# A change to a kernel

A Trainium2 kernel in Tile. Each change is traced through the code before it is run; then its result is given, and at the end why.

## The inputs

From the reference program:

~~~python
D_MODEL = 1024
BATCH = 1
SEQ = 256
DEPTH = 2
N_A_LAYERS = DEPTH // 2
N_B_LAYERS = DEPTH - N_A_LAYERS
A_CHUNK = 128
A_GROUPS = 8
A_WIDTH = 2 * D_MODEL
A_GROUP_DIM = A_WIDTH // A_GROUPS
B_HEADS = 16
B_HEAD_DIM = D_MODEL // B_HEADS
B_BLOCK = 256
B_TOPK = 3
B_QCHUNK = 32
N_EXPERTS = 64
TOP_K = 8
N_GROUPS = 8
TOPK_GROUPS = 4
EXPERT_DIM = 256
SHARED_DIM = 256
ROUTED_SCALE = 2.5
MOE_ROW_BLOCK = 128
RMS_EPS = 1e-6
LN_EPS = 1e-5
NEG_INF = -1e30
DEPTH_2 = 4
N_MIXERS = 3
BLOCK = 128
ROPE_THETA = 10000.0
NORM_EPS = 1e-6
A_HEADS = 8
A_HEAD_DIM = D_MODEL // (2 * A_HEADS)
A_V_DIM = 2 * A_HEAD_DIM
A_IN = 4 * A_HEADS * A_HEAD_DIM + A_HEADS * A_V_DIM
B_HEAD_DIM_2 = D_MODEL // B_HEADS
B_IN = 3 * B_HEADS * B_HEAD_DIM_2
C_HEADS = 16
C_KV_HEADS = 2
C_GROUP = C_HEADS // C_KV_HEADS
C_HEAD_DIM = 64
WINDOW = 128
C_IN = (C_HEADS + 2 * C_KV_HEADS) * C_HEAD_DIM
ROPE_DIM = 64
FFN_HIDDEN = -(-8 * D_MODEL // (3 * 256)) * 256
N_A = (DEPTH_2 + 2) // 3
def setup_inputs(seed=0):
    out = dict(first_inputs(seed))
    for name, value in second_inputs(seed + 1).items():
        if name != "x":
            out[name + "_2"] = value
    return out
def setup_inputs(seed=0):
    import zlib
    import numpy as np
    out = dict(_drawn_inputs(seed))
    spreads = {}
    factors = {'norm_mix': 6.261,
     'a_b_in': 4.754,
     'a_ln_g': 8.0,
     'a_ln_b': 8.0,
     'a_b_s': 5.034,
     'kv_norm': 8.0,
     'kv_ada_b': 2.694,
     'c_sinks_2': 4.524,
     'norm_ffn': 5.451,
     'moe_bias': 4.111}
    for name, (base, spread) in spreads.items():
        noise = np.random.default_rng([zlib.crc32(name.encode()), seed]).standard_normal(out[name].shape)
        drawn = base * np.exp(spread * noise) if base else spread * noise
        out[name] = __import__('jax').numpy.asarray(drawn.astype(out[name].dtype))
    for name, factor in factors.items():
        out[name] = (out[name] * factor).astype(out[name].dtype)
    return out
~~~

## The kernel

This version passes the check below. Parts that the changes do not touch are left out, as marked.

~~~python
import math
from contextlib import ExitStack
import concourse.bass as bass
import concourse.tile as tile
from concourse import mybir
from numpy import float32 as np_f32
F32 = mybir.dt.float32
F32R = mybir.dt.float32r
BF16 = mybir.dt.bfloat16
I32 = mybir.dt.int32
AF = mybir.ActivationFunctionType
OP = mybir.AluOpType
AX = mybir.AxisListType
D = 1024
S = 256
NE = 64
RMS_EPS = 1e-6
# ... lines 18 to 42 stand in the diff
        self.upto = upto
        e = ctx.enter_context
        self.cst = e(tc.tile_pool(name="cst", bufs=1))
        self.ring = e(tc.tile_pool(name="ring", bufs=RINGN))
        self.sm = e(tc.tile_pool(name="sm", bufs=24))
# ... lines 48 to 50 left out
    def phase(self, tags, banks, small=False):
        self.stack.close()
        self.ps = self.stack.enter_context(self.tc.tile_pool(name="ps", bufs=1, space=bass.MemoryType.PSUM,
                                                             reuse_waits="tile"))
        self.banks = banks
        self.pp = self.stack.enter_context(self.tc.tile_pool(name="pp", bufs=1, reuse_waits="tile"))
        self.rp = self.stack.enter_context(self.tc.tile_pool(name="rp", bufs=1, reuse_waits="tile")) if small else None
        self.tags = tags
        self.nload = 0
    def T(self, tag, shape, dt=F32):
        return self.pp.tile([128] + list(shape), dt, name=tag, tag=tag, bufs=self.tags[tag])
    def ts(self, n, p=128, dt=F32):
        return self.sm.tile([p, n], dt, name="sm", tag="sm", padded_shape=[128, 8])
    def col(self):
        return self.colp.tile([128, 8], F32, name="col", tag="col")
    def pw(self, tag, shape=(512,)):
        return self.ps.tile([128] + list(shape), F32, name=tag, tag=tag, bufs=self.banks[tag])
    def consts(self):
        nc, c = self.nc, self.cst
        it = self.T("a1", [128], I32)
        nc.gpsimd.iota(it, pattern=[[1, 128]], base=0, channel_multiplier=-1)
        self.ident = c.tile([128, 128], F32, name="ident")
        nc.vector.tensor_scalar(self.ident, it, 0.0, None, op0=OP.is_equal)
        self.gt = c.tile([128, 128], F32, name="gt")
        nc.vector.tensor_scalar(self.gt, it, 0.0, None, op0=OP.is_gt)
        self.le = c.tile([128, 128], F32, name="le")
        nc.vector.tensor_scalar(self.le, it, 0.0, None, op0=OP.is_le)
# ... lines 78 to 91 left out
    def load(self, srcs, shape):
        srcs = srcs if isinstance(srcs, list) else [srcs]
        n = RINGN + self.tags.get("r2", 0)
        self.nload += 1
        if "r2" in self.tags and self.nload % n % 2 == 0:
            t = self.T("r2", shape)
        else:
            t = self.ring.tile([128] + list(shape), F32, name="w", tag="w")
        for j, src in enumerate(srcs):
            self.nc.sync.dma_start(t if len(srcs) == 1 else t[:, j], src)
        return t
    def parts(self, f, h, l):
        self.nc.scalar.copy(h, f)
        self.nc.vector.tensor_sub(l, f, h.bitcast(F32))
    def split(self, w):
        h = self.T("hw", list(w.shape[1:]), F32R)
        l = self.T("lw", list(w.shape[1:]), F32R)
        self.parts(w, h, l)
        return h, l
    def colload(self, src):
        t = self.col()
        self.nc.gpsimd.dma_start(t, src.rearrange("(p k) -> p k", k=8))
        return t
    def bc(self, src, n):
        return bass.AP(tensor=src.tensor, offset=src.offset, ap=[[0, 128], [1, n]])
    def row(self, tag, src, n):
        t = self.T(tag, [n])
        self.nc.gpsimd.dma_start(t, self.bc(src, n))
        return t
    def rstd(self, srcs, n, eps):
# ... lines 122 to 129 left out
        else:
            nc.vector.tensor_scalar(a, ss, eps, None, op0=OP.add)
        nc.gpsimd.tensor_tensor(r, a, self.mhalf[:, 0:1], op=OP.pow)
        return r
    def norm_row(self, x):
        r = self.rstd([x], D, RMS_EPS)
# ... lines 136 to 162 stand in the diff
        nc = self.nc
        nc.tensor.matmul(out, wa[0], xa[0], start=start, stop=False)
        nc.tensor.matmul(out, wa[0], xa[1], start=False, stop=False)
        nc.tensor.matmul(out, wa[1], xa[0], start=False, stop=stop)
    def units_of(self, w, c0, n):
        wv = w.rearrange("(p k) n -> p k n", k=8)
        kn = 2048 // n
        return [self.load(wv[:, kn * j:kn * j + kn, c0:c0 + n], [kn, n]) for j in range(8 // kn)]
    def proj_rows(self, h, units, n, tag="A"):
        ws = [self.split(u) for u in units]
        kn = 8 // len(units)
        ps = [self.pw(tag), self.pw(tag)]
        for t in range(2):
            for k in range(8):
                hw, lw = ws[k // kn]
                if len(hw.shape) == 4:
                    wk = hw[:, :, k % kn, :], lw[:, :, k % kn, :]
                    o = ps[t][:, 0:n].rearrange("p (a b) -> p a b", a=2)
                else:
                    wk = hw[:, k % kn, :], lw[:, k % kn, :]
                    o = ps[t][:, 0:n]
                self.mm3(o, (h[t][0][:, k], h[t][1][:, k]), wk, k == 0, k == 7)
        return ps
    def out_unit(self, w, u):
        return self.load(w.rearrange("(m p) n -> p m n", p=128)[:, 2 * u:2 * u + 2], [2, D])
    def acc_units(self, accs, items, first, last):
        nc = self.nc
        items = [(a, self.split(u)) for a, u in items]
        for t in range(2):
            tk = slice(t * 128, t * 128 + 128)
            for n, (a, w) in enumerate(items):
                for m in range(2):
                    st = first and n == 0 and m == 0
                    sp = last and n == len(items) - 1 and m == 1
                    for (x, y, s0, s1) in ((0, 0, st, False), (0, 1, False, False), (1, 0, False, sp)):
                        for half in range(2):
# ... lines 199 to 205 stand in the diff
        nc.scalar.dma_start(cc, self.i["c"][0].rearrange("(p k) -> p k", k=8))
        sc = self.col()
        nc.scalar.activation(sc, cc, AF.Silu)
        self.crep = self.cst.tile([128, 8, 32], F32, name="crep")
        nc.vector.tensor_copy(self.crep, sc[:, :, None].to_broadcast([128, 8, 32]))
    def ada_steps(self, w, b, n, kind, res):
        nc = self.nc
        st = {}
        def unit(half, j):
            if half == 0 and j == 0:
# ... lines 216 to 218 left out
                else:
                    st["b"] = self.T("kx", [D])
                    nc.gpsimd.dma_start(st["b"][0:1], b[None, n * D:(n + 1) * D])
                    res["v"] = self.T("gr", [D])
# ... lines 223 to 229 stand in the diff
            if j == 0:
# ... lines 231 to 237 stand in the diff
                    nc.tensor.matmul(q[hp, k:k + 1], row[:, bass.ds(k, 64, step=8)], self.sel[:, 0:1],
                                     start=True, stop=True)
                nc.vector.tensor_add(res["v"][hp], q[hp, 0:8], st["b"][hp])
            else:
                cs = slice(half * 512, half * 512 + 512)
                nc.vector.tensor_add(row[0:1], row[0:1], st["b"][0:1, cs])
                nc.tensor.matmul(q, self.sel, row, start=True, stop=True)
                nc.scalar.copy(res["v"][:, cs], q)
        return [lambda h=h, j=j: unit(h, j) for h in range(2) for j in range(2)]
    def gain(self, g, sc):
# ... lines 248 to 272 stand in the diff
                g = 4 * q + j
# ... lines 274 to 281 stand in the diff
            nc.vector.bn_aggr(mv, st[:, t])
            a, r, nm = self.ts(1), self.ts(1), self.ts(1)
            nc.vector.tensor_scalar(a, mv[:, 1:2], LN_EPS, None, op0=OP.add)
# ... lines 285 to 330 stand in the diff
        for half in range(2):
            cs = slice(512 * half, 512 * half + 512)
            y = self.T("n2", [512])
            nc.vector.tensor_mul(y, accs[t][half], g[:, cs])
            nc.vector.tensor_add(self.x[t][:, cs], self.x[t][:, cs], y)
    def swiglu_full(self, hf, wg, wu, wd, out):
# ... lines 337 to 356 stand in the diff
        rt = {}
        wr = self.T("n2", [8, NE])
# ... lines 359 to 365 stand in the diff
        sc = rp.tile([128, 2, NE], F32, name="sc", tag="sc")
        nc.scalar.activation(sc, ps[:, 0:2], AF.Sigmoid)
        ch = rp.tile([128, 2, NE], F32, name="ch", tag="ch")
        nc.vector.tensor_add(ch, sc, eb[:, None, :].to_broadcast([128, 2, NE]))
# ... lines 370 to 373 left out
        gs = rp.tile([128, 2, 8], F32, name="gs", tag="gs")
        nc.vector.tensor_add(gs.rearrange("p t g -> p (t g)"), m8[:, :, 0], m8[:, :, 1])
        gk = rp.tile([128, 2, 8], F32, name="gk", tag="gk")
# ... lines 377 to 387 left out
        nc.vector.tensor_scalar(pen, gk, 3.5, NEG, op0=OP.is_gt, op1=OP.mult)
        nc.vector.tensor_tensor(ch.rearrange("p t (g e) -> p (t g) e", g=8),
                                ch.rearrange("p t (g e) -> p (t g) e", g=8),
                                pen.rearrange("p t g -> p (t g)")[:, :, None].to_broadcast([128, 16, 8]), op=OP.add)
        msk = rp.tile([128, 2, NE], F32, name="msk", tag="msk")
        for t in range(2):
            t8 = rp.tile([128, 8], F32, name="t8", tag="t8")
# ... lines 395 to 401 stand in the diff
            nc.tensor.matmul(pc[0:NE, 1, 0:1], msk[:, t], self.ones[:, 0:1], start=t == 0, stop=t == 1)
        kr = rp.tile([NE, NE], F32, name="kr", tag="kr")
        nc.vector.scalar_tensor_tensor(kr, pc[0:NE, 0], 64.0, self.io[0:NE, 0:NE], op0=OP.mult, op1=OP.subtract)
        cc = rp.tile([NE, 1], F32, name="cc", tag="cc")
        nc.vector.tensor_copy(cc, pc[0:NE, 1, 0:1])
        kc = rp.tile([NE, 1], F32, name="kc", tag="kc")
        nc.vector.tensor_scalar(kc, cc, 64.0, self.pio[0:NE, 0:1], op0=OP.mult, op1=OP.subtract)
        cmp = rp.tile([NE, NE], F32, name="cmp", tag="cmp")
        rk = rp.tile([NE, 1], F32, name="rk", tag="rk")
# ... lines 411 to 417 stand in the diff
        rt["ids"] = ids
# ... lines 419 to 421 left out
        nc.vector.tensor_reduce(s2, wt, axis=AX.X, op=OP.add)
        nc.vector.reciprocal(s2, s2)
        for t in range(2):
# ... lines 425 to 443 stand in the diff
        pos = rp.tile([128, 2, NE], F32, name="pos", tag="pos")
        nc.vector.scalar_tensor_tensor(pos, pp[:, 0:2], 1.0, mr, op0=OP.add, op1=OP.mult)
        nc.vector.tensor_scalar(pos, pos, -1.0, None, op0=OP.add)
        rt["pos"] = pos
# ... lines 448 to 451 left out
        nc.vector.tensor_copy(rr[:, :, :, 1], wk)
        nc.vector.tensor_sub(rr[:, :, :, 2], wk, rr[:, :, :, 1].bitcast(F32))
        rt["rr"] = rr
        wo = rp.tile([128, 2, NE], F32, name="wo", tag="wo")
        for t in range(2):
# ... lines 457 to 470 stand in the diff
        px = self.ts(1)
        nc.vector.tensor_copy(px[0:NE], p2[0:NE, 0, 0:1])
# ... lines 473 to 479 stand in the diff
        nc.vector.tensor_copy(oid, p3[0:1, 0:2])
        rt["nov"], rt["oid"] = nov, oid
        return rt
    def expert_w(self, li, e):
        i = self.i
        def one(w, kk):
            src = w[li, bass.ds(e, 1)]
            return src.rearrange("o (p k) n -> p (o k) n", k=8) if kk == 8 else \
                src.rearrange("o (m p) n -> p (o m) n", p=128)
        return (lambda: self.load(one(i["moe_w_gate"], 8), [8, 256]),
                lambda: self.load(one(i["moe_w_up"], 8), [8, 256]),
# ... lines 491 to 503 stand in the diff
        P = self.T("n2", [2, S], F32R)
        for b, (r0, cap) in enumerate(groups):
            m = 128 // cap
            for t in range(2):
                nc.vector.tensor_tensor(
                    P[:, t, 128 * b:128 * b + 128].rearrange("p (m c) -> p m c", m=m),
                    self.io[:, None, 0:cap].to_broadcast([128, m, cap]),
# ... lines 511 to 517 stand in the diff
                        nc.tensor.matmul(ps[:, kk, 0:n], x[:, t, bass.ds(k + kk, 128, step=8)], P[:, t, 0:n],
                                         start=t == 0 and q == 0, stop=t == 1 and q == 1)
                nc.scalar.activation(xg[:, k + kk, 0:n], ps[:, kk, 0:n], AF.Identity,
                                     scale=gm[:, k + kk:k + kk + 1], bias=sh[:, k + kk:k + kk + 1])
        return P, xg
    def group(self, li, b, r0, cap, P, xg, y):
        nc, rt = self.nc, self.rt
# ... lines 525 to 529 left out
        wd = [f[2]() for f in w]
# ... lines 531 to 535 left out
        for j in range(m):
            js = slice(j * cap, j * cap + cap)
            nc.vector.tensor_copy(tw[js, 0:3], pa[js, 4 * j:4 * j + 3])
        nc.vector.tensor_scalar(tw[:, 0:1], tw[:, 0:1], -1.0, None, op0=OP.add)
# ... lines 540 to 546 stand in the diff
                    nc.tensor.matmul(gu[j * cap:j * cap + cap, q],
                                     xg[:, k, s0 + j * cap:s0 + j * cap + cap], ww[j][:, k],
                                     start=k == 0, stop=k == 7)
        a = self.T("a1", [256])
        nc.scalar.activation(a, gu[:, 0], AF.Silu)
        nc.vector.tensor_mul(a, a, gu[:, 1])
        pT = self.pw("C", (4, 128))
        for f in range(2):
            nc.tensor.transpose(pT[:, f], a[:, 128 * f:128 * f + 128], self.ident)
        aT = self.T("a1", [2, 128])
        nc.vector.tensor_copy(aT, pT[:, 0:2])
# ... lines 558 to 564 stand in the diff
                    nc.tensor.matmul(py[js], aT[:, f, js], wd[j][:, f, cs], start=f == 0, stop=f == 1)
            nc.scalar.activation(yh[:, cs], py, AF.Copy, scale=tw[:, 3:4])
            nc.vector.scalar_tensor_tensor(yl[:, cs], py, tw[:, 3:4], yh[:, cs].bitcast(F32),
                                           op0=OP.mult, op1=OP.subtract)
# ... lines 569 to 575 stand in the diff
                nc.vector.tensor_add(y[:, t, cs], y[:, t, cs], ps)
    def moe_consts(self):
        nc, c = self.nc, self.cst
# ... lines 579 to 584 left out
        while j < NE:
            n = j
            while n < NE and CAPS[n] == CAPS[j]:
# ... lines 588 to 628 stand in the diff
        with tc.For_i(0, n, 1) as j:
            e = nc.sync.value_load(rt["oid"][0:1, 0, bass.ds(j, 1)], min_val=0, max_val=NE - 1)
            r = nc.vector.value_load(rt["oid"][0:1, 1, bass.ds(j, 1)], min_val=0, max_val=NE - 1)
            wc = self.ts(2)
# ... lines 633 to 639 stand in the diff
        nc.vector.tensor_copy(self.ib, self.ident)
        self.mc = c.tile([128, 128], BF16, name="mc")
        nc.vector.memset(self.mc, 0.0)
        nc.gpsimd.affine_select(self.mc, self.mc, pattern=[[-1, 128]], compare_op=OP.is_ge, fill=NEG,
# ... lines 644 to 654 left out
    def rope_tables(self):
        nc, c = self.nc, self.cst
        pi = c.tile([128, 2], I32, name="posi")
# ... lines 658 to 669 left out
        for off, add in ((0.25, math.pi / 2), (0.0, 0.0)):
# ... lines 671 to 683 left out
        self.rope = c.tile([128, 2, 2, 2, 64], F32, name="rope")
# ... lines 685 to 700 left out
        ps = self.pw("C", (4, 128))
# ... lines 702 to 727 left out
    def softmax(self, c, kT, win, sm, sink=None):
# ... lines 729 to 746 left out
        n2 = nm.rearrange("p (a b) -> p a b", b=2)
# ... lines 748 to 766 left out
        ps = self.pw("C", (4, 128))
# ... lines 768 to 781 left out
    def softmax_pair(self, c, kT, vs, win, out, sink=None):
        nc = self.nc
        sm = self.T("sm", [2, 3, 128])
        su = self.softmax(c, kT, win, sm, sink)
        rs = self.ts(4)
        nc.vector.reciprocal(rs, su)
        for a in range(2):
            nc.vector.tensor_scalar(sm[:, a, 0], sm[:, a, 0], rs[:, 2 * a:2 * a + 1], None, op0=OP.mult)
            nc.vector.tensor_scalar(sm[:, a, 1:3], sm[:, a, 1:3], rs[:, 2 * a + 1:2 * a + 2], None, op0=OP.mult)
        yield
        pts = [self.pT(sm[:, a]) for a in range(2)]
        yield
        self.parts(self.pv_pair(pts, vs), *out)
    def stick_pair(self, c, kT, vs, out):
        nc = self.nc
        st, pts = [], []
# ... lines 798 to 814 left out
        for ps, fl, z, l in st:
# ... lines 816 to 829 left out
        sm = self.T("sm", [2, 3, 128])
# ... lines 831 to 844 left out
        on = self.T("a1", [2, 128])
# ... lines 846 to 856 left out
    def stages(self, cores, n):
        for _ in range(n):
            if self.coming:
                self.under.append(self.coming.pop(0)())
# ... lines 861 to 867 stand in the diff
        step = lambda n: self.stages(None, n)
        for g in range(2):
# ... lines 870 to 884 stand in the diff
    def of_chunk(o, n):
        return o[n // 2][0][:, n % 2], o[n // 2][1][:, n % 2]
    def attn_out(self, o, wo):
        accs = self.accs()
        it = [(tuple(self.of_chunk(o, 2 * u + m) for m in range(2)), self.out_unit(wo, u)) for u in range(4)]
        self.acc_units(accs, it, True, True)
        return accs
# ... lines 892 to 901 stand in the diff
                           lambda c, k, v, o: self.stick_pair(c, k, self.of_pair(v), o))
    def diff(self, h, inst, layer):
        nc, i = self.nc, self.i
        w = i["a_w_in_2"][inst]
        li = 0.8 - 0.6 * math.exp(-0.3 * layer)
# ... lines 907 to 909 left out
        pr = self.T("a1", [2, 64])
        nc.vector.tensor_tensor(pr, l4[:, :, 0], l4[:, :, 1], op=OP.mult)
        nc.vector.tensor_reduce(s, pr, axis=AX.X, op=OP.add)
# ... lines 913 to 927 left out
        ps = self.proj_rows(h, self.units_of(w, 1024, 256), 256)
# ... lines 929 to 944 left out
    def ffn(self, h, li):
# ... lines 946 to 949 left out
        accs, pend = None, []
        for u in range(nu):
            cs = slice(256 * u, 256 * u + 256)
# ... lines 953 to 955 left out
            pt = self.pw("C", (2, 2, 128))
            for t in range(2):
# ... lines 958 to 962 left out
                tk = slice(128 * t, 128 * t + 128)
# ... lines 964 to 971 left out
    def add_normed(self, accs, g, t):
        nc = self.nc
        r = self.rstd(accs[t], D, RMS_EPS)
        for half in range(2):
            cs = slice(512 * half, 512 * half + 512)
            y = self.T("n2", [512])
            nc.vector.scalar_tensor_tensor(y, accs[t][half], r, g[:, cs], op0=OP.mult, op1=OP.mult)
            nc.vector.tensor_add(self.x[t][:, cs], self.x[t][:, cs], y)
# ... lines 980 to 986 stand in the diff
            g = self.colload(ng[li, 2])
            if kind == 0:
                accs = self.diff(h, inst, li)
# ... lines 990 to 992 left out
                accs = self.window(h)
# ... lines 994 to 1000 stand in the diff
            if li < 3:
                g = self.colload(ng[li + 1, 0])
            accs = self.ffn(h, li)
            h = []
# ... lines 1005 to 1011 stand in the diff
        for t in range(2):
            self.nc.sync.dma_start(self.out[0, 128 * t:128 * t + 128], self.x[t])
    def start(self):
        self.x = [self.cst.tile([128, D], F32, name=f"x{t}") for t in range(2)]
        for t in range(2):
            self.nc.sync.dma_start(self.x[t], self.i["x"][0, 128 * t:128 * t + 128])
# ... lines 1018 to 1024 stand in the diff
        R = [[{} for _ in range(6)] for _ in range(2)]
        K = [{}, {}]
# ... lines 1027 to 1075 stand in the diff
            xn = self.norm_row(self.x[t])
            nc.vector.tensor_mul(self.x[t], xn, gf)
# ... lines 1078 to 1107 left out
~~~

## The check

Each version is built for the chip and then run in the instruction-level simulator with its race detector on. The run must end, and the outputs must be finite and agree with the reference within bounds. A version can fail by a data race, a semaphore race, a deadlock, NaN or inf, wrong values, a read of memory that it has not written, or a refusal by the build. The simulator fills memory that was never written with NaN and refuses most reads of bytes that still belong to an earlier tile. Tile gives a tile its slot at its first write; tiles of one tag take their slots in the order in which the code first writes them, while other ready work may be reordered; a deadlock over slots is found when the kernel is built.

## Change 1, to the kernel above

~~~diff
--- before.py
+++ after.py
@@ -18,25 +18,24 @@
 LN_EPS = 1e-5
 NEG = -1e30
 RINGN = 3
-GMLP_TAGS = dict(z8=2, h4=4, ob=6, kx=5, gr=1, n2=4, j=1, a1=4, ar=1, hw=3, lw=3)
+GMLP_TAGS = dict(z8=2, wT=1, uu=2, h4=4, ob=16, kx=5, gr=1, n2=5, j=1, a1=2, ar=1, hw=3, lw=3)
 MOBA_TAGS = dict(h4=8, ob=8, qz=1, kx=3, v=2, gr=1, n2=4, ro=2, sm=2, pt=4, j=1, a1=4, ar=1, hw=3, lw=3)
 TAGS2 = dict(h4=4, ob=8, qz=1, kx=4, v=2, gr=1, n2=4, ro=2, sm=2, pt=4, j=1, a1=4, hw=4, lw=4)
-MOE_TAGS = dict(a8=1, xg=2, x8=2, y8=1, kx=2, gr=2, y4=4, n2=4, a1=6, r2=5, ar=1, j=1)
-ACB = dict(A=4, B=2, C=2)
-MOEP = dict(A=4, B=2, C=2)
+MOE_TAGS = dict(a8=1, xg=2, x8=2, y8=1, kx=2, gr=1, y4=4, n2=4, a1=6, r2=5, ar=1, j=1)
+BANKS1 = dict(A=3, B=2, C=2, E=1)
+BANKS2 = dict(A=4, B=2, C=2)
+BANKSX = dict(G=2, X=2, C=1, Y=2, E=1)
 DENSE = 2
 CLASSES = [(128, 10), (64, 20), (32, 32)]
 CAPS = [S] * DENSE + [c for c, n in CLASSES for _ in range(n)]
 def place_order():
-    r, lists = DENSE, []
+    out = [((r + 0.5) / DENSE, 0, ("full", r)) for r in range(DENSE)]
+    r = DENSE
     for c, n in CLASSES:
         m = 128 // c
-        lists.append([(r + m * j, c) for j in range(n // m)])
+        out += [((j + 0.5) * m / n, m, ("part", r + m * j, c)) for j in range(n // m)]
         r += n
-    out = []
-    for j in range(max(len(x) for x in lists)):
-        out += [x[j] for x in lists if j < len(x)]
-    return out
+    return [x for _, _, x in sorted(out)]
 class Net:
     def __init__(self, ctx, tc, ins, out, taps=None, upto=None):
         self.tc, self.nc, self.i, self.out = tc, tc.nc, ins, out
@@ -136,27 +135,28 @@
         xn = self.T("kx", [D])
         self.nc.vector.tensor_scalar(xn, x, r, None, op0=OP.mult)
         return xn
-    def rows_to(self, xn, g, sh, f):
+    def rows_to(self, xn, mods, f):
         nc = self.nc
         for q in range(2):
             p = self.pw("C", (4, 128))
             for j in range(4):
                 nc.tensor.transpose(p[:, j], xn[:, bass.ds(4 * q + j, 128, step=8)], self.ident)
             ks = slice(4 * q, 4 * q + 4)
-            o = f(ks)
-            nc.vector.tensor_tensor(o, p, g[:, ks, None].to_broadcast([128, 4, 128]), op=OP.mult)
-            if sh is not None:
-                nc.vector.tensor_tensor(o, o, sh[:, ks, None].to_broadcast([128, 4, 128]), op=OP.add)
-            yield ks, o
-    def to_T(self, xn, g, sh=None):
-        hh, hl = self.T("h4", [8, 128], F32R), self.T("h4", [8, 128], F32R)
-        for ks, f in self.rows_to(xn, g, sh, lambda ks: self.T("n2", [4, 128])):
-            self.parts(f, hh[:, ks], hl[:, ks])
-        return hh, hl
+            for n, (g, sh) in enumerate(mods):
+                o = f(n, ks)
+                nc.vector.tensor_tensor(o, p, g[:, ks, None].to_broadcast([128, 4, 128]), op=OP.mult)
+                if sh is not None:
+                    nc.vector.tensor_tensor(o, o, sh[:, ks, None].to_broadcast([128, 4, 128]), op=OP.add)
+                yield n, ks, o
+    def to_T(self, xn, *mods):
+        h = [(self.T("h4", [8, 128], F32R), self.T("h4", [8, 128], F32R)) for _ in mods]
+        for n, ks, f in self.rows_to(xn, mods, lambda n, ks: self.T("n2", [4, 128])):
+            self.parts(f, h[n][0][:, ks], h[n][1][:, ks])
+        return h
     def to_full(self, xn, g, sh):
         hf = self.T("a8", [8, S])
         for t in range(2):
-            for _ in self.rows_to(xn[t], g, sh, lambda ks: hf[:, ks, 128 * t:128 * t + 128]):
+            for _ in self.rows_to(xn[t], [(g, sh)], lambda n, ks: hf[:, ks, 128 * t:128 * t + 128]):
                 pass
         return hf
     def mm3(self, out, wa, xa, start, stop):
@@ -199,7 +199,7 @@
                             nc.tensor.matmul(accs[t][half], a[m][x][:, tk],
                                              w[y][:, m, half * 512:half * 512 + 512], start=s0, stop=s1)
     def accs(self):
-        return [[self.pw("A"), self.pw("A")] for _ in range(2)]
+        return [[self.pw("A"), self.pw("A")], [self.pw("A"), self.pw("E" if "E" in self.banks else "A")]]
     def ada_init(self):
         nc = self.nc
         cc = self.col()
@@ -223,7 +223,7 @@
             c0 = n * D + half * 512
             t = self.load(w.rearrange("(p k) n -> p k n", k=8)[:, 4 * j:4 * j + 4, c0:c0 + 512], [4, 512])
             if j == 0:
-                st["ps"] = self.pw("B")
+                st["ps"] = self.pw("E")
             for g in range(4):
                 nc.tensor.matmul(st["ps"][32 * g:32 * g + 32], self.crep[:, 4 * j + g], t[:, g],
                                  start=j == 0, stop=j == 1)
@@ -231,7 +231,7 @@
                 return
             row = self.T("ar", [512])
             nc.vector.tensor_copy(row, st["ps"])
-            q = self.pw("C")
+            q = self.pw("E")
             if kind == "col":
                 hp = slice(64 * half, 64 * half + 64)
                 for k in range(8):
@@ -248,25 +248,14 @@
         r = self.col()
         self.nc.vector.scalar_tensor_tensor(r, sc, 1.0, g, op0=OP.add, op1=OP.mult)
         return r
-    def gmlp(self, h, fill):
+    def mix_weights(self):
         nc, i = self.nc, self.i
-        win = i["a_w_in"][0]
-        z = [self.T("z8", [2048]), self.T("z8", [2048])]
-        bu = self.cst.tile([128, 16], F32, name="bu")
-        nc.gpsimd.dma_start(bu, i["a_b_in"][0, 0:2048].rearrange("(m p) -> p m", p=128))
-        st = self.sm.tile([128, 2, 4, 6], F32, name="bst", tag="bst", bufs=1)
-        for q in range(4):
-            if q % 2 == 0:
-                bv = self.row("kx", i["a_b_in"][0, 2048 + 512 * q:], 1024)
-            ps = self.proj_rows(h, self.units_of(win, 2048 + 512 * q, 512), 512)
-            cs = slice(512 * q, 512 * q + 512)
-            for t in range(2):
-                nc.vector.tensor_add(z[t][:, cs], ps[t], bv[:, 512 * (q % 2):512 * (q % 2) + 512])
-                nc.scalar.activation(z[t][:, cs], z[t][:, cs], AF.Gelu_apprx_tanh)
-                nc.vector.bn_stats(st[:, t, q], z[t][:, cs])
-            fill()
-        ws, wT = self.T("kx", [8, 128]), self.T("kx", [8, 128])
+        self.wT = self.T("wT", [8, 128])
+        self.bs = self.cst.tile([128, 8], F32, name="bs")
+        ws = self.T("kx", [8, 128])
+        br = self.T("a1", [128])
         nc.gpsimd.dma_start(ws, i["a_w_s"][0].rearrange("g t s -> t g s"))
+        nc.gpsimd.dma_start(br[0:8], i["a_b_s"][0])
         for q in range(2):
             p = self.pw("C", (4, 128))
             for j in range(4):
@@ -274,8 +263,24 @@
                 nc.gpsimd.affine_select(ws[:, g], ws[:, g], pattern=[[-1, 128]], compare_op=OP.is_ge, fill=0.0,
                                         base=0, channel_multiplier=1)
                 nc.tensor.transpose(p[:, j], ws[:, g], self.ident)
-            nc.scalar.copy(wT[:, 4 * q:4 * q + 4], p)
-        bs = self.row("kx", i["a_b_s"][0, 0], 1024).rearrange("p (g t) -> p g t", g=8)
+            nc.scalar.copy(self.wT[:, 4 * q:4 * q + 4], p)
+        p = self.pw("C", (4, 128))
+        nc.tensor.transpose(p[:, 0, 0:8], br[0:8], self.ident[0:8, 0:8])
+        nc.scalar.copy(self.bs, p[:, 0, 0:8])
+    def gmlp(self, h, fill):
+        nc, i = self.nc, self.i
+        win = i["a_w_in"][0]
+        z = [self.T("z8", [2048]), self.T("z8", [2048])]
+        st = self.sm.tile([128, 2, 4, 6], F32, name="bst", tag="bst", bufs=1)
+        for q in range(4):
+            bv = self.row("n2", i["a_b_in"][0, 2048 + 512 * q:], 512)
+            ps = self.proj_rows(h, self.units_of(win, 2048 + 512 * q, 512), 512)
+            cs = slice(512 * q, 512 * q + 512)
+            for t in range(2):
+                nc.vector.tensor_add(z[t][:, cs], ps[t], bv)
+                nc.scalar.activation(z[t][:, cs], z[t][:, cs], AF.Gelu_apprx_tanh)
+                nc.vector.bn_stats(st[:, t, q], z[t][:, cs])
+            fill()
         sc = []
         for t in range(2):
             mv = self.ts(2)
@@ -285,46 +290,44 @@
             nc.gpsimd.tensor_tensor(r, a, self.mhalf[:, 0:1], op=OP.pow)
             nc.vector.tensor_scalar(nm, mv[:, 0:1], r, -1.0, op0=OP.mult, op1=OP.mult)
             sc.append((r, nm))
-        for hf in range(2):
-            cs = slice(1024 * hf, 1024 * hf + 1024)
-            lg = self.row("kx", i["a_ln_g"][0, 1024 * hf:], 1024)
-            lb = self.row("kx", i["a_ln_b"][0, 1024 * hf:], 1024)
+        y = []
+        for q in range(4):
+            cs = slice(512 * q, 512 * q + 512)
+            lg = self.row("n2", i["a_ln_g"][0, 512 * q:], 512)
+            lb = self.row("n2", i["a_ln_b"][0, 512 * q:], 512)
+            bu = self.row("n2", i["a_b_in"][0, 512 * q:], 512)
             for t in range(2):
                 nc.scalar.activation(z[t][:, cs], z[t][:, cs], AF.Identity, scale=sc[t][0], bias=sc[t][1])
                 nc.vector.tensor_mul(z[t][:, cs], z[t][:, cs], lg)
                 nc.vector.tensor_add(z[t][:, cs], z[t][:, cs], lb)
-        accs = None
-        pend = []
-        wv = win.rearrange("(p k) n -> p k n", k=8)
-        for u in range(8):
-            w = self.split(self.load(wv[:, :, 256 * u:256 * u + 256], [8, 256]))
-            yh, yl = self.T("ob", [2, S], F32R), self.T("ob", [2, S], F32R)
-            for m in range(2):
-                f = 2 * u + m
-                ps = self.pw("B", (2, S))
-                ms = slice(m * 128, m * 128 + 128)
-                for t in range(2):
-                    for k in range(8):
-                        self.mm3(ps[:, 0, 128 * t:128 * t + 128], (w[0][:, k, ms], w[1][:, k, ms]),
-                                 (h[t][0][:, k], h[t][1][:, k]), k == 0, k == 7)
-                for c in range(2):
-                    tk = slice(c * 128, c * 128 + 128)
-                    nc.tensor.matmul(ps[:, 1, tk], z[c][:, f * 128:f * 128 + 128], wT[:, u], start=True, stop=True)
-                uu, y = self.T("a1", [S]), self.T("a1", [2, 128])
-                nc.scalar.activation(uu, ps[:, 0], AF.Gelu_apprx_tanh, bias=bu[:, f:f + 1])
-                nc.vector.tensor_tensor(y, ps[:, 1].rearrange("p (c t) -> p c t", c=2),
-                                        bs[:, u, None].to_broadcast([128, 2, 128]), op=OP.add)
-                y = y.rearrange("p c t -> p (c t)")
-                nc.vector.tensor_mul(y, uu, y)
-                self.parts(y, yh[:, m], yl[:, m])
-            if accs is None:
-                accs = self.accs()
-            if len(pend) == 2 or (pend and u < 7):
-                self.acc_units(accs, [pend.pop(0)], u == 1, False)
+            ps = self.proj_rows(h, self.units_of(win, 512 * q, 512), 512)
+            y += [(self.T("ob", [2, S], F32R), self.T("ob", [2, S], F32R)) for _ in range(2)]
+            for t in range(2):
+                tk = slice(128 * t, 128 * t + 128)
+                u = self.T("uu", [512])
+                nc.vector.tensor_add(u, ps[t], bu)
+                nc.scalar.activation(u, u, AF.Gelu_apprx_tanh)
+                sv = self.pw("B", (2, 256))
+                for g in range(2):
+                    gs = slice(256 * g, 256 * g + 256)
+                    nc.tensor.matmul(sv[:, g], self.wT[:, 2 * q + g], z[t][:, 512 * q + 256 * g:512 * q + 256 * g + 256],
+                                     start=True, stop=True)
+                    nc.vector.scalar_tensor_tensor(u[:, gs], sv[:, g], self.bs[:, 2 * q + g:2 * q + g + 1], u[:, gs],
+                                                   op0=OP.add, op1=OP.mult)
+                p = self.pw("C", (2, 2, 128))
+                for g in range(2):
+                    for m in range(2):
+                        c = 256 * g + 128 * m
+                        nc.tensor.transpose(p[:, g, m], u[:, c:c + 128], self.ident)
+                for g in range(2):
+                    self.parts(p[:, g], y[2 * q + g][0][:, :, tk], y[2 * q + g][1][:, :, tk])
             fill()
-            pend.append((((yh[:, 0], yl[:, 0]), (yh[:, 1], yl[:, 1])), self.out_unit(i["a_w_out"][0], u)))
-            fill()
-        self.acc_units(accs, pend, False, True)
+        it = [(tuple((yh[:, m], yl[:, m]) for m in range(2)), self.out_unit(i["a_w_out"][0], u))
+              for u, (yh, yl) in enumerate(y)]
+        accs = self.accs()
+        self.acc_units(accs, it[0:3], True, False)
+        self.acc_units(accs, it[3:5], False, False)
+        self.acc_units(accs, it[5:8], False, True)
         return accs
     def add_gated(self, accs, g, t):
         nc = self.nc
@@ -337,20 +340,20 @@
         nc = self.nc
         a = self.T("n2", [2, S])
         for m in range(2):
-            ps = self.pw("B", (2, S))
+            ps = self.pw("G", (2, S))
             ms = slice(128 * m, 128 * m + 128)
             for q, w in enumerate((wg, wu)):
                 for k in range(8):
                     nc.tensor.matmul(ps[:, q], w[:, k, ms], hf[:, k], start=k == 0, stop=k == 7)
             nc.scalar.activation(a[:, m], ps[:, 0], AF.Silu)
             nc.vector.tensor_mul(a[:, m], a[:, m], ps[:, 1])
-        accs = self.accs()
         for t in range(2):
             for half in range(2):
+                cs = slice(512 * half, 512 * half + 512)
+                ps = self.pw("Y")
                 for m in range(2):
-                    nc.tensor.matmul(accs[t][half], a[:, m, 128 * t:128 * t + 128],
-                                     wd[:, m, 512 * half:512 * half + 512], start=m == 0, stop=m == 1)
-        out(accs)
+                    nc.tensor.matmul(ps, a[:, m, 128 * t:128 * t + 128], wd[:, m, cs], start=m == 0, stop=m == 1)
+                out(t, cs, ps)
     def route(self, hf, li):
         nc, i = self.nc, self.i
         rp = self.rp
@@ -359,7 +362,7 @@
         nc.gpsimd.dma_start(wr, i["moe_router"][li].rearrange("(p k) e -> p k e", k=8))
         eb = rp.tile([128, NE], F32, name="eb", tag="eb")
         nc.gpsimd.dma_start(eb, self.bc(i["moe_bias"][li], NE))
-        ps = self.pw("C", (8, NE))
+        ps = self.pw("X", (8, NE))
         for t in range(2):
             for k in range(8):
                 nc.tensor.matmul(ps[:, t], hf[:, k, t * 128:t * 128 + 128], wr[:, k], start=k == 0, stop=k == 7)
@@ -395,7 +398,7 @@
             nc.vector.max(t8, ch[:, t])
             nc.vector.match_replace(msk[:, t], in_to_replace=t8, in_values=ch[:, t], imm_value=-3e38)
         nc.vector.tensor_scalar(msk, msk, -2e38, None, op0=OP.is_lt)
-        pc = self.pw("C", (8, NE))
+        pc = self.pw("X", (8, NE))
         for t in range(2):
             nc.tensor.matmul(pc[:, 0], self.ones, msk[:, t], start=t == 0, stop=t == 1)
         for t in range(2):
@@ -411,7 +414,7 @@
         nc.vector.tensor_scalar(cmp, kr, kc, 0.0, op0=OP.is_gt, op1=OP.add, accum_out=rk)
         pm = rp.tile([NE, NE], F32, name="pm", tag="pm")
         nc.vector.tensor_scalar(pm, self.io[0:NE, 0:NE], rk, None, op0=OP.is_equal)
-        pi = self.pw("C", (8, NE))
+        pi = self.pw("X", (8, NE))
         nc.tensor.matmul(pi[0:1, 0], self.pio[0:NE, 0:1], pm, start=True, stop=True)
         ids = rp.tile([1, NE], I32, name="ids", tag="ids")
         nc.vector.tensor_copy(ids, pi[0:1, 0])
@@ -425,19 +428,19 @@
             nc.vector.tensor_scalar(wt[:, t], wt[:, t], s2[:, t:t + 1], 2.5, op0=OP.mult, op1=OP.mult)
         mr = rp.tile([128, 2, NE], F32, name="mr", tag="mr")
         wk = rp.tile([128, 2, NE], F32, name="wk", tag="wk")
-        pt = self.pw("C", (4, 128))
+        pt = self.pw("X", (4, 128))
         for j, src in enumerate((msk, wt)):
             for t in range(2):
                 nc.tensor.transpose(pt[0:NE, 2 * j + t], src[:, t], self.ident)
         tT = self.T("n2", [4, 128])[0:NE]
         nc.scalar.copy(tT, pt[0:NE])
-        pr = self.pw("C", (8, NE))
+        pr = self.pw("X", (8, NE))
         for j in range(4):
             nc.tensor.matmul(pr[:, j], tT[:, j], pm, start=True, stop=True)
         nc.vector.tensor_copy(mr, pr[:, 0:2])
         nc.scalar.copy(wk, pr[:, 2:4])
         rt["w"] = wk
-        pp = self.pw("C", (8, NE))
+        pp = self.pw("X", (8, NE))
         nc.tensor.matmul(pp[:, 0], self.gt, mr[:, 0], start=True, stop=True)
         nc.tensor.matmul(pp[:, 1], self.ones, mr[:, 0], start=True, stop=False)
         nc.tensor.matmul(pp[:, 1], self.gt, mr[:, 1], start=False, stop=True)
@@ -457,14 +460,14 @@
             nc.vector.tensor_tensor(wo[:, t], pos[:, t], self.caps, op=OP.is_ge)
         nc.vector.tensor_mul(wo, wo, wk)
         rt["wo"] = wo
-        po = self.pw("C", (8, NE))
+        po = self.pw("X", (8, NE))
         nc.tensor.matmul(po[0:NE, 0, 0:1], pm, cc, start=True, stop=True)
         nc.tensor.matmul(po[0:NE, 0, 1:2], pm, self.pio[0:NE, 0:1], start=True, stop=True)
         fl = rp.tile([NE, 2], F32, name="fl", tag="fl")
         nc.vector.tensor_tensor(fl[:, 0:1], po[0:NE, 0, 0:1], self.capc, op=OP.is_gt)
         idc = rp.tile([NE, 1], F32, name="idc", tag="idc")
         nc.vector.tensor_copy(idc, po[0:NE, 0, 1:2])
-        p2 = self.pw("C", (8, NE))
+        p2 = self.pw("X", (8, NE))
         nc.tensor.matmul(p2[0:NE, 0, 0:1], self.gt[0:NE, 0:NE], fl[:, 0:1], start=True, stop=True)
         nc.tensor.matmul(p2[0:1, 1, 0:1], fl[:, 0:1], self.ones[0:NE, 0:1], start=True, stop=True)
         q = rp.tile([NE, NE], F32, name="q", tag="q")
@@ -473,7 +476,7 @@
         nc.vector.tensor_scalar(q, self.io[0:NE, 0:NE], px[0:NE], fl[:, 0:1], op0=OP.is_equal, op1=OP.mult)
         nov = rp.tile([1, 2], I32, name="nov", tag="nov")
         nc.vector.tensor_copy(nov[:, 0:1], p2[0:1, 1, 0:1])
-        p3 = self.pw("C", (8, NE))
+        p3 = self.pw("X", (8, NE))
         nc.tensor.matmul(p3[0:1, 0], idc, q, start=True, stop=True)
         nc.tensor.matmul(p3[0:1, 1], self.pio[0:NE, 0:1], q, start=True, stop=True)
         oid = rp.tile([1, 2, NE], I32, name="oid", tag="oid")
@@ -491,13 +494,10 @@
                 lambda: self.load(one(i["moe_w_down"], 2), [2, 1024]))
     def rank_id(self, r):
         return self.nc.sync.value_load(self.rt["ids"][0:1, r:r + 1], min_val=0, max_val=NE - 1)
-    def add_weighted(self, accs, y, wcol):
-        nc = self.nc
-        for t in range(2):
-            for half in range(2):
-                cs = slice(512 * half, 512 * half + 512)
-                nc.vector.scalar_tensor_tensor(y[:, t, cs], accs[t][half], wcol(t), y[:, t, cs],
-                                               op0=OP.mult, op1=OP.add)
+    def add_weighted(self, y, wcol):
+        def out(t, cs, ps):
+            self.nc.vector.scalar_tensor_tensor(y[:, t, cs], ps, wcol(t), y[:, t, cs], op0=OP.mult, op1=OP.add)
+        return out
     def gather(self, groups, xh, xl, gm, sh):
         nc, rt = self.nc, self.rt
         n = len(groups) * 128
@@ -511,7 +511,7 @@
                     rt["pos"][:, t, r0:r0 + m, None].to_broadcast([128, m, cap]), op=OP.is_equal)
         xg = self.T("xg", [8, S])
         for k in range(0, 8, 2):
-            ps = self.pw("C", (2, S))
+            ps = self.pw("X", (2, S))
             for kk in range(2):
                 for t in range(2):
                     for q, x in enumerate((xh, xl)):
@@ -540,7 +540,7 @@
         nc.vector.tensor_add(tw[:, 3:4], tw[:, 1:2], tw[:, 2:3])
         pt = self.T("a1", [S], F32R)
         nc.vector.tensor_scalar(pt, self.io, tw[:, 0:1], None, op0=OP.is_equal)
-        gu = self.pw("B", (2, 256))
+        gu = self.pw("G", (2, 256))
         for q, ww in enumerate((wg, wu)):
             for k in range(8):
                 for j in range(m):
@@ -558,7 +558,7 @@
         yh, yl = self.T("y4", [1024], F32R), self.T("y4", [1024], F32R)
         for half in range(2):
             cs = slice(512 * half, 512 * half + 512)
-            py = self.pw("C")
+            py = self.pw("Y")
             for f in range(2):
                 for j in range(m):
                     js = slice(j * cap, j * cap + cap)
@@ -569,7 +569,7 @@
         for t in range(2):
             for half in range(2):
                 cs = slice(512 * half, 512 * half + 512)
-                ps = self.pw("C")
+                ps = self.pw("Y")
                 tk = slice(t * 128, t * 128 + 128)
                 nc.tensor.matmul(ps, pt[:, tk], yh[:, cs], start=True, stop=False)
                 nc.tensor.matmul(ps, pt[:, tk], yl[:, cs], start=False, stop=True)
@@ -588,41 +588,49 @@
                 n += 1
             nc.vector.memset(self.caps[:, j:n], float(CAPS[j]))
             j = n
-        p = self.pw("C", (8, NE))
+        p = self.pw("X", (8, NE))
         nc.tensor.matmul(p[0:NE, 0, 0:1], self.caps[0:1, 0:NE], self.ones[0:1, 0:1], start=True, stop=True)
         self.capc = c.tile([NE, 1], F32, name="capc")
         nc.vector.tensor_copy(self.capc, p[0:NE, 0, 0:1])
-    def moe(self, li, xn, g, sh, gate, after_route=()):
+    def moe(self, li, xn, g, sh, gate, early=(), late=()):
         nc, i = self.nc, self.i
         hf = self.to_full(xn, g, sh)
         self.rt = rt = self.route(hf, li)
         xh, xl = self.T("x8", [2, D], F32R), self.T("x8", [2, D], F32R)
         for t in range(2):
             self.parts(xn[t], xh[:, t], xl[:, t])
-        for f in after_route:
+        y = self.T("y8", [2, D])
+        for f in early:
             f()
-        y = self.T("y8", [2, D])
-        def first(accs):
-            for t in range(2):
-                for half in range(2):
-                    nc.scalar.copy(y[:, t, 512 * half:512 * half + 512], accs[t][half])
         self.swiglu_full(hf, self.load(i["sh_w_gate"][li].rearrange("(p k) n -> p k n", k=8), [8, 256]),
                          self.load(i["sh_w_up"][li].rearrange("(p k) n -> p k n", k=8), [8, 256]),
-                         self.load(i["sh_w_down"][li].rearrange("(m p) n -> p m n", p=128), [2, D]), first)
-        for r in range(DENSE):
-            w = [f() for f in self.expert_w(li, self.rank_id(r))]
-            self.swiglu_full(hf, *w, lambda accs: self.add_weighted(accs, y, lambda t: rt["w"][:, t, r:r + 1]))
+                         self.load(i["sh_w_down"][li].rearrange("(m p) n -> p m n", p=128), [2, D]),
+                         lambda t, cs, ps: nc.scalar.copy(y[:, t, cs], ps))
         order = place_order()
-        for b in range(0, len(order), 2):
-            gr = order[b:b + 2]
-            P, xg = self.gather(gr, xh, xl, g, sh)
-            for j, (r0, cap) in enumerate(gr):
-                self.group(li, j, r0, cap, P, xg, y)
-        self.overflow(li, g, sh, y)
-        for t in range(2):
-            z = self.T("kx", [D])
-            nc.vector.tensor_mul(z, y[:, t], gate["v"])
-            nc.vector.tensor_add(self.x[t], self.x[t], z)
+        part = [x[1:] for x in order if x[0] == "part"]
+        late = list(late)
+        nl = len(late)
+        done = 0
+        for n, x in enumerate(order):
+            if x[0] == "full":
+                r = x[1]
+                w = [f() for f in self.expert_w(li, self.rank_id(r))]
+                self.swiglu_full(hf, *w, self.add_weighted(y, lambda t, r=r: rt["w"][:, t, r:r + 1]))
+            else:
+                if done % 2 == 0:
+                    P, xg = self.gather(part[done:done + 2], xh, xl, g, sh)
+                self.group(li, done % 2, x[1], x[2], P, xg, y)
+                done += 1
+            while late and (nl - len(late)) * len(order) < (n + 1) * nl:
+                late.pop(0)()
+            if n == len(order) // 2:
+                self.overflow(li, g, sh, y)
+        for t in range(2):
+            for half in range(2):
+                cs = slice(512 * half, 512 * half + 512)
+                z = self.T("n2", [512])
+                nc.vector.tensor_mul(z, y[:, t, cs], gate["v"][:, cs])
+                nc.vector.tensor_add(self.x[t][:, cs], self.x[t][:, cs], z)
     def overflow(self, li, g, sh, y):
         nc, tc, rt = self.nc, self.tc, self.rt
         n = nc.values_load(rt["nov"][0:1, 0:1], min_val=0, max_val=NE)
@@ -633,7 +641,7 @@
             nc.vector.tensor_copy(wc, rt["wo"][:, :, bass.ds(r, 1)].rearrange("p t o -> p (t o)"))
             w = [f() for f in self.expert_w(li, e)]
             hf = self.to_full([self.norm_row(x) for x in self.x], g, sh)
-            self.swiglu_full(hf, *w, lambda accs: self.add_weighted(accs, y, lambda t: wc[:, t:t + 1]))
+            self.swiglu_full(hf, *w, self.add_weighted(y, lambda t: wc[:, t:t + 1]))
     def attn_consts(self):
         nc, c = self.nc, self.cst
         self.ib = c.tile([128, 128], BF16, name="ib")
@@ -861,7 +869,7 @@
             for g in list(self.under):
                 if next(g, self) is self:
                     self.under.remove(g)
-    def attend(self, wq, q0, hq, wk, k0, hk, wv, v0, hv, wo, rope, core):
+    def attend(self, wq, q0, hq, wk, k0, hk, wv, v0, hv, wo, rope, core, fill=lambda: None):
         nc = self.nc
         o = [(self.T("ob", [2, S], F32R), self.T("ob", [2, S], F32R)) for _ in range(4)]
         self.under, self.coming = [], []
@@ -870,15 +878,18 @@
             kT = self.k_T(self.proj_rows(hk, self.units_of(wk, k0 + 512 * g, 512), 512), rope)
             if g:
                 step(2)
+            fill()
             self.q_T(self.proj_rows(hq, self.units_of(wq, q0 + 512 * g, 512), 512), rope)
             v = self.T("v", [2, 512])
             self.coming += [lambda c=c, kT=kT, v=v, n=4 * g + c: core(
                 c, kT[:, c], v[:, :, 128 * c:128 * c + 128], self.of_chunk(o, n)) for c in range(4)]
             step(1 if g == 0 else 2)
+            fill()
             ps = self.proj_rows(hv, self.units_of(wv, v0 + 512 * g, 512), 512)
             for t in range(2):
                 nc.scalar.copy(v[:, t], ps[t])
             step(1)
+            fill()
         step(9)
         return self.attn_out(o, wo)
     @staticmethod
@@ -892,10 +903,10 @@
     @staticmethod
     def of_pair(v):
         return lambda a, t: v[:, t, 64 * a:64 * a + 64]
-    def moba(self, hk, hq):
+    def moba(self, hk, hq, fill):
         i = self.i
         return self.attend(i["b_w_q"][0], 0, hq, i["kv_w_k"], 0, hk, i["kv_w_v"], 0, hk, i["b_w_o"][0], False,
-                           lambda c, k, v, o: self.softmax_pair(c, k, self.of_pair(v), False, o))
+                           lambda c, k, v, o: self.softmax_pair(c, k, self.of_pair(v), False, o), fill)
     def stick(self, h):
         w = self.i["b_w_in_2"][0]
         return self.attend(w, 0, h, w, 1024, h, w, 2048, h, self.i["b_w_out_2"][0], False,
@@ -980,7 +991,7 @@
     def second(self):
         ng = self.i["norm_gains_2"]
         g = self.colload(ng[0, 0])
-        h = [self.to_T(self.norm_row(x), g) for x in self.x]
+        h = [self.to_T(self.norm_row(x), (g, None))[0] for x in self.x]
         for li in range(4):
             kind, inst = li % 3, li // 3
             gr = self.row("gr", ng[li, 1], D)
@@ -994,7 +1005,7 @@
             h = []
             for t in range(2):
                 self.add_normed(accs, gr, t)
-                h.append(self.to_T(self.norm_row(self.x[t]), g))
+                h += self.to_T(self.norm_row(self.x[t]), (g, None))
             if self.upto == f"sa{li}":
                 return
             gr = self.row("gr", ng[li, 3], D)
@@ -1005,7 +1016,7 @@
             for t in range(2):
                 self.add_normed(accs, gr, t)
                 if li < 3:
-                    h.append(self.to_T(self.norm_row(self.x[t]), g))
+                    h += self.to_T(self.norm_row(self.x[t]), (g, None))
             if self.upto == f"sf{li}":
                 return
     def store(self):
@@ -1018,7 +1029,7 @@
     def run(self):
         nc, i = self.nc, self.i
         self.start()
-        self.phase(GMLP_TAGS, ACB)
+        self.phase(GMLP_TAGS, BANKS1)
         self.ada_init()
         self.consts()
         kinds = ["col", "col", "row", "col", "col", "row"]
@@ -1027,49 +1038,53 @@
         def steps(li, *ns):
             return [f for n in ns for f in self.ada_steps(i["ada_w"][li], i["ada_b"][li], n, kinds[n], R[li][n])]
         xn = [self.norm_row(x) for x in self.x]
+        gm = self.colload(i["norm_mix"][0])
         for f in steps(0, 1, 0):
             f()
-        todo = steps(0, 2, 4, 3)
+        self.mix_weights()
+        todo = []
         def fill():
-            if todo:
-                todo.pop(0)()
-        g = self.gain(self.colload(i["norm_mix"][0]), R[0][1]["v"])
-        h = [self.to_T(x, g, R[0][0]["v"]) for x in xn]
+            for f in todo[0:2]:
+                f()
+            del todo[0:2]
+        def rest():
+            while todo:
+                fill()
+        todo += steps(0, 2, 4, 3)
+        h = [self.to_T(x, (self.gain(gm, R[0][1]["v"]), R[0][0]["v"]))[0] for x in xn]
         accs = self.gmlp(h, fill)
-        while todo:
-            fill()
+        rest()
+        xn = []
         for t in range(2):
             self.add_gated(accs, R[0][2]["v"], t)
         if self.upto == "gmlp":
             return self.store()
-        self.phase(MOE_TAGS, MOEP, small=True)
+        self.phase(MOE_TAGS, BANKSX, small=True)
         self.moe_consts()
         xn = [self.norm_row(x) for x in self.x]
         g = self.gain(self.colload(i["norm_ffn"][0]), R[0][4]["v"])
         kv = [f for n in (1, 0) for f in self.ada_steps(i["kv_ada_w"], i["kv_ada_b"], n, "col", K[n])]
-        self.moe(0, xn, g, R[0][3]["v"], R[0][5], steps(1, 1, 0) + kv + steps(0, 5))
+        self.moe(0, xn, g, R[0][3]["v"], R[0][5], steps(1, 1, 0) + kv, steps(0, 5))
         if self.upto == "moe0":
             return self.store()
-        self.phase(MOBA_TAGS, ACB)
+        self.phase(MOBA_TAGS, BANKS1)
         self.attn_consts()
         self.attn_tiles()
-        xn = [self.norm_row(x) for x in self.x]
+        todo += steps(1, 2, 4, 3)
         gk = self.gain(self.colload(i["kv_norm"]), K[1]["v"])
         gq = self.gain(self.colload(i["norm_mix"][1]), R[1][1]["v"])
-        hk = [self.to_T(x, gk, K[0]["v"]) for x in xn]
-        hq = [self.to_T(x, gq, R[1][0]["v"]) for x in xn]
-        accs = self.moba(hk, hq)
-        for f in steps(1, 2, 4, 3):
-            f()
+        h = [self.to_T(self.norm_row(x), (gk, K[0]["v"]), (gq, R[1][0]["v"])) for x in self.x]
+        accs = self.moba([a[0] for a in h], [a[1] for a in h], fill)
+        rest()
         for t in range(2):
             self.add_gated(accs, R[1][2]["v"], t)
         if self.upto == "moba":
             return self.store()
-        self.phase(MOE_TAGS, MOEP, small=True)
+        self.phase(MOE_TAGS, BANKSX, small=True)
         xn = [self.norm_row(x) for x in self.x]
         g = self.gain(self.colload(i["norm_ffn"][1]), R[1][4]["v"])
         self.moe(1, xn, g, R[1][3]["v"], R[1][5], steps(1, 5))
-        self.phase(TAGS2, ACB)
+        self.phase(TAGS2, BANKS2)
         self.attn_tiles()
         gf = self.row("gr", i["final_norm"], D)
         for t in range(2):
~~~

### Trace

1. The hunks, in order.
- Constants: `GMLP_TAGS` gains `wT`, `uu`, `ob=16`, `n2=5`, and `a1` drops to 2; `MOE_TAGS` has `gr=1` and keeps `a8=1`, `kx=2`. Bank maps become `BANKS1`, `BANKS2`, `BANKSX`. `place_order` now returns a sorted mix of full and part entries.
- `rows_to`/`to_T`/`to_full`: a list of (gain, shift) pairs; tags `C`, `h4`, `n2`, `a8`.
- `accs`: the last tile comes from `E` where that exists. `ada_steps`: both PSUM tiles use `E`.
- `mix_weights` is new; `gmlp` is rewritten with tokens on partitions; tags `z8`, `n2`, `ob`, `uu`, banks A, B, C.
- `swiglu_full`: banks `G` and `Y`, with a per-half callback; `route`, `gather`, `group` and `moe_consts` move to `X`, `G`, `Y`.
- `moe`: early and late steps, interleaved experts, `overflow` moved inside the loop, and the final add in `n2` halves.
- `attend`/`moba` gain `fill`; `second` and `run` follow the new signatures.

2. Bank totals. `BANKS1` is 3+2+2+1 = 8, `BANKS2` is 4+2+2 = 8, `BANKSX` is 2+2+1+2+1 = 8. A partition has 8 banks of 2 KiB, so each fits. Each tile such as `(2, S)` or `(8, NE)` fp32 fills at most 2 KiB. `BANKS2` has no `E`, and `accs` falls back to `A=4` there; the printed ada calls run only in phases with `E`.

3. `ada_steps` with `E=1`. `st["ps"]` is written over j=0 and j=1, then `nc.vector.tensor_copy(row, st["ps"])` is its last reader, and only afterwards is `q = self.pw("E")` written. The two lifetimes do not overlap. Does `accs` meet a half-open `E`? In `gmlp`, `todo` holds 12 steps and `fill` takes two, so each fill ends on j=1; four fills in the first loop and four possible ones in the second drain it before `self.accs()`. In `attend` six fills drain twelve. That closes by the counts.

4. `gmlp` slots. `ob`: four trips each create two pairs, 16 tiles, equal to `ob=16`; all are read by the final `acc_units`. `n2`: a trip holds `lg`, `lb`, `bu`, three of five. `acc_units` with three items splits three weights, equal to `hw=3`. The eight `out_unit` loads over `RINGN=3` wait only on splits, and those splits need nothing from later loads. `z8` stays at 2 and both are live throughout.

5. `gmlp` arithmetic. `sv[:, g] = wT[:, 2q+g].T @ z` puts output token on the partition and 256 channels along the row, so the bias per token is `self.bs[:, 2q+g]`, a `[128,1]` column obtained by transposing `br[0:8]`. Vector reads one PSUM tensor and one SBUF tensor, which is legal. `p[:, g, m]` transposes 128 channels, and `parts(p[:, g], ...)` writes `[128, 2, 128]` into `y[2q+g][0][:, :, tk]`; shapes agree.

6. `place_order` by hand. DENSE=2 gives full entries at 0.25 and 0.75. For c=128, m=1: ten at (j+0.5)/10. For c=64, m=2: ten at (j+0.5)/10. For c=32, m=4: eight at (j+0.5)/8. The total is 30. Before the full entry at 0.75 come seven of the first class (0.05 to 0.65), seven of the second, six of the third (0.0625 to 0.6875) and the first full one: 21. At a tie on 0.75 the full entry sorts first, its second key being 0. So the second full expert is n=21.

7. Parts order. Is the pairing of `part` still consistent with `done`? Parts are taken in the same sorted order, `done % 2 == 0` gathers two, and there are 28 of them, so no half pair is left.

8. `overflow` is called where `n == len(order) // 2`, that is n=15. By then 16 entries have run, one of them full. Which outer tiles are live across it? `hf` from `hf = self.to_full(xn, g, sh)` is a tile of tag `a8`, and the full expert at n=21 still reads it in `self.swiglu_full(hf, *w, self.add_weighted(...))`.

9. Inside the loop of `overflow` stands `hf = self.to_full([self.norm_row(x) for x in self.x], g, sh)`, and `to_full` opens with `hf = self.T("a8", [8, S])`. `MOE_TAGS` gives `a8=1`. The first write of this second `a8` tile, the `tensor_tensor` into `hf[:, ks, ...]`, needs the only slot. The slot is released after all accessors of the outer `hf`, including the matmuls `hf[:, k]` at n=21.

10. Could the scheduler run expert n=21 ahead of the loop? The call comes after `with tc.For_i(0, n, 1) as j:` in the code, and its matmuls write `G` tiles; the loop body writes earlier tiles of that tag, and tiles of one tag take their slots in the order in which the code first writes them. So the body waits for a release that lies behind the loop, and the work behind the loop waits for the body. The runtime trip count does not matter, since slots are given at build. Before the change `overflow` followed all dense experts, so `a8` was free by then.

11. Other holdings across the loop. `late` has four steps; pops fall at n=0, 7, 15 and 22. The row bias `st["b"]` in `kx` is thus live from n=0 to n=22, leaving one `kx` slot for the two `norm_row` tiles in the loop. That can turn over only if the second waits for the transposes of the first; it is tight but not needed for the finding. `P` and `xg` of a half-used pair are also live, with `n2=4` and `xg=2`; the loop takes one printed `n2`, and no `xg`.

12. Weighing. The certain fault is the single `a8` slot: the outer `hf` is read at n=21, and the loop at n=15 needs its slot. It shows already in the first `moe` call, and no schedule avoids it. No earlier fault appeared in the printed lines of the `gmlp` phase. The forecast is a slot deadlock found when the kernel is built.

Verdict before the run: it deadlocks (chance of passing: 4 in 100).

### Result

The version deadlocked.

~~~text
DeadlockException: Deadlock detected!
Tile kx_4291 (needed by I-4246, BassTileLoopBlock from kernel.py::637) is waiting for a slot of tag 'kx' (without tag= or offset=, a tile's tag is its name) of pool 'pp' (bufs=2); only 1 of that tag's slots is held (by kx_2093), but this control-flow block can't start until as many are free as its body uses.
If the tiles on a line above must be live at the same time, raise bufs= for their tag or give some of them another tag.
  line 1119, in kernel: with tile.TileContext(nc) as tc:
~~~

## Trying a fix

The block of the `For_i` loop in `overflow` wants every `kx` slot its body uses free together: two, because `norm_row` makes one tile per entry of `self.x`. Of bufs=2, kx_2093 holds one. In `moe(0)` that is `st["b"]` of `steps(0, 5)`, written at n=0 and last read by the fourth late step, at n=22. The call at `n == len(order) // 2`, n=15, falls inside that span, so step 11 erred in letting one slot turn over. The `a8` conflict of steps 8 to 10 stands behind it, up to n=21. A repair by moving the call needs both spans closed before it. At n=22 the pops precede the call, so one later place serves both and keeps `overflow` between experts; larger `kx` and `a8` would cost space.

~~~diff
--- before.py
+++ after.py
@@ -624,5 +624,5 @@
             while late and (nl - len(late)) * len(order) < (n + 1) * nl:
                 late.pop(0)()
-            if n == len(order) // 2:
+            if n == 3 * len(order) // 4:
                 self.overflow(li, g, sh, y)
         for t in range(2):
~~~

With 30 entries the call falls at n=22, after the fourth late step and after the second full expert at n=21, so both `kx` slots and `a8` can be released. By then 21 parts are done; an open pair holds one `P` of `n2=4` and one `xg`, while the loop needs one `n2`. No space is added. What remains is a fault in the later phases, or in left-out lines, that the deadlock hid. Chance of passing: 80 in 100.

The patched version passed the check.

The run confirms that at n=22 the loop block gets its slots. It does not show the `a8` conflict on its own, because the one move closes both spans, and the patched version was not run on a chip. The patch cures the fault for the check. It gives up seven entries of the chosen place: `overflow` still stands between experts, but later than the middle. Raising `kx` to 3 and `a8` to 2 would be another repair; it was not run. That `kx_2093` is `st["b"]` is read from the printed lines and not from the message, and the loop's count of one `n2` passes over the lines of `rstd` that are left out.

## Why change 1 failed

The rule is the message's: a control-flow block can't start until as many slots of a tag are free as its body uses. A tile whose last reader cannot run before the loop therefore has to be counted as held, whatever the runtime trip count. Here the reader of `st["b"]` at n=22 needs a load into `w` or `r2`, and the matmuls on `hf` at n=21 write `G` tiles. The loop body writes earlier tiles of these tags, so neither reader can run ahead of it.

Before the change `overflow` followed all dense experts, and the ada steps had run in `after_route`, so neither `hf` nor `st["b"]` was held across the loop. In the second `moe` call `late` is empty, so by the code only the `a8` conflict would stand there.

On a chip. The build stops while the instructions are being ordered, so no program exists and nothing reaches a chip.

The trace in hindsight. The forecast was right, but its cause was not the one reported. Steps 8 to 10 and 12 blamed the `a8` slot; the message names `kx`. The `a8` conflict also stands in the code, and the patched version calls the loop behind it, at n=22; no run tested it alone.

Step 11 saw the live `kx` tile but is false in "That can turn over only if the second waits for the transposes of the first": by the message the block needs both slots free before it starts, so the two tiles cannot take turns in the one slot left. The step thus set aside the fault that the build reported. Its pops 0, 7, 15, 22 and the n=21 of step 6 recount correctly.

To carry over. When a loop block is moved among other work, count for each tag the slots its body uses and the slots held across it by tiles whose last reader cannot run before it. Slots are not tiles: this body writes four `C` tiles in `to_full` with C=1, and the patched version passed.
